# A change to a kernel

A Trainium2 kernel in raw Bass. Each change is traced through the code before it is run; then its result is given, and at the end why.

## The inputs

From the reference program:

~~~python
D_MODEL = 1024
BATCH = 1
SEQ = 1024
DEPTH = 1
DEC_BATCH = 8
DEC_SEQ = 4
PAST_LEN = 2048
PAGE_SIZE = 128
N_HEADS = 8
N_KV_HEADS = 2
HEAD_DIM = 64
Q_GROUP = N_HEADS // N_KV_HEADS
WINDOW = 128
ATTN_WIDTH = N_HEADS * HEAD_DIM
KV_WIDTH = N_KV_HEADS * HEAD_DIM
SGU_GROUPS = 4
SGU_WIDTH = D_MODEL // 2
SGU_GROUP_DIM = SGU_WIDTH // SGU_GROUPS
CHUNK = 128
N_GROUPS = 4
EXPERTS_PER_GROUP = 4
N_EXPERTS = N_GROUPS * EXPERTS_PER_GROUP
TOP_K = 2
D_EXPERT = 256
D_IN = ATTN_WIDTH + 2 * KV_WIDTH + 2 * SGU_WIDTH + 2 * D_MODEL
EPS = 1e-6
NEG_INF = -1e30
kernel_name = "hybrid_swa_sink_sgu_hmoe_step"
_drawn_inputs = setup_inputs
def setup_inputs(seed: int = 0) -> dict:
    key = jax.random.key(seed)
    ks = jax.random.split(key, 26)
    def nrm(k, shape, scale):
        return jax.random.normal(k, shape, jnp.float32) * scale
    cache_shape = (DEPTH, DEC_BATCH, WINDOW, N_KV_HEADS, HEAD_DIM)
    return {
        "x_prompt": nrm(ks[0], (BATCH, SEQ, D_MODEL), 1.0),
        "x_sample": nrm(ks[1], (DEC_BATCH, DEC_SEQ, D_MODEL), 1.0),
        "cache_k_win": nrm(ks[2], cache_shape, 1.0),
        "cache_v_win": nrm(ks[3], cache_shape, 1.0),
        "norm1_g": 1.0 + nrm(ks[4], (DEPTH, D_MODEL), 0.02),
        "w_in": nrm(ks[5], (DEPTH, D_MODEL, D_IN), D_MODEL ** -0.5),
        "q_norm_g": 1.0 + nrm(ks[6], (DEPTH, HEAD_DIM), 0.02),
        "k_norm_g": 1.0 + nrm(ks[7], (DEPTH, HEAD_DIM), 0.02),
        "attn_sinks": nrm(ks[8], (DEPTH, N_HEADS), 0.5),
        "ln_v_g": 1.0 + nrm(ks[9], (DEPTH, SGU_WIDTH), 0.02),
        "ln_v_b": nrm(ks[10], (DEPTH, SGU_WIDTH), 0.02),
        "w_spatial": nrm(ks[11], (DEPTH, SGU_GROUPS, CHUNK, CHUNK), 0.5 * CHUNK ** -0.5),
        "b_spatial": 1.0 + nrm(ks[12], (DEPTH, SGU_GROUPS, CHUNK), 0.1),
        "w_branch_a": nrm(ks[13], (DEPTH, ATTN_WIDTH, D_MODEL), ATTN_WIDTH ** -0.5),
        "w_branch_b": nrm(ks[14], (DEPTH, SGU_WIDTH, D_MODEL), SGU_WIDTH ** -0.5),
        "w_out": nrm(ks[15], (DEPTH, D_MODEL, D_MODEL), D_MODEL ** -0.5),
        "norm2_g": 1.0 + nrm(ks[16], (DEPTH, D_MODEL), 0.02),
        "w_router_group": nrm(ks[17], (DEPTH, D_MODEL, N_GROUPS), D_MODEL ** -0.5),
        "b_router_group": nrm(ks[18], (DEPTH, N_GROUPS), 0.01),
        "w_router_expert": nrm(ks[19], (DEPTH, D_MODEL, N_EXPERTS), D_MODEL ** -0.5),
        "b_router_expert": nrm(ks[20], (DEPTH, N_EXPERTS), 0.01),
        "w_exp_gate": nrm(ks[21], (DEPTH, N_EXPERTS, D_MODEL, D_EXPERT), D_MODEL ** -0.5),
        "w_exp_up": nrm(ks[22], (DEPTH, N_EXPERTS, D_MODEL, D_EXPERT), D_MODEL ** -0.5),
        "w_exp_down": nrm(ks[23], (DEPTH, N_EXPERTS, D_EXPERT, D_MODEL), D_EXPERT ** -0.5),
    }
def setup_inputs(seed=0):
    import zlib
    import numpy as np
    out = dict(_drawn_inputs(seed))
    spreads = {}
    factors = {'q_norm_g': 7.52,
     'k_norm_g': 2.701,
     'attn_sinks': 64.0,
     'ln_v_g': 24.016,
     'ln_v_b': 22.647,
     'b_router_group': 3.91,
     'b_router_expert': 12.592,
     'norm2_g': 3.42}
    for name, (base, spread) in spreads.items():
        noise = np.random.default_rng([zlib.crc32(name.encode()), seed]).standard_normal(out[name].shape)
        drawn = base * np.exp(spread * noise) if base else spread * noise
        out[name] = __import__('jax').numpy.asarray(drawn.astype(out[name].dtype))
    for name, factor in factors.items():
        out[name] = (out[name] * factor).astype(out[name].dtype)
    return out
~~~

## The kernel

This version passes the check below. Parts that the changes do not touch are left out, as marked.

~~~python
import itertools
import math
from contextlib import ExitStack
import concourse.bass as bass
from concourse import mybir
F32 = mybir.dt.float32
F32R = mybir.dt.float32r
I32 = mybir.dt.int32
ALU = mybir.AluOpType
ACT = mybir.ActivationFunctionType
AX_X = mybir.AxisListType.X
P = 128
D = 1024
KD = D // P
SEQ = 1024
DEC_B, DEC_T = 8, 4
NS = DEC_B * DEC_T
NTOK = SEQ + NS
PT = SEQ // P
NT = PT + 1
# ... lines 21 to 26 left out
SG = 4
# ... lines 28 to 33 left out
TC = NTOK // 3
EARLY = ((0,), (1,), ())
LATE = sum(len(ks) for ks in EARLY)
NG, EPG = 4, 4
NE = NG * EPG
NR = NG + NE
# ... lines 40 to 43 left out
MOST_STEPS = (2 * NTOK + NE * (SLOT - 1)) // SLOT
MOST_STEPS += MOST_STEPS % 2
# ... lines 46 to 51 stand in the diff
DMA = 16
def rows(t):
    return P if t < PT else NS
def toks(t):
    return slice(t * P, t * P + rows(t))
# ... lines 57 to 62 left out
        mm = eng.matmul(out, ll, rh, start=False, stop=last and k == nk - 1)
# ... lines 64 to 66 left out
def bank(psum, n):
    return psum[:, n, :]
# ... lines 69 to 74 left out
        self.eng, self.sem, self.n = eng, sem, 0
    def did(self, ins):
        self.n += 1
        ins.then_inc(self.sem, 1)
        self.eng.wait_ge(self.sem, self.n)
class Flow:
    def __init__(self, sem, start=2):
        self.sem, self.start = sem, start
# ... lines 83 to 86 left out
    def wait(self, eng, n):
        eng.wait_ge(self.sem, self.after(n))
# ... lines 89 to 91 left out
def attention_phase(nc, io, keep, psum):
    ident, hT, oaT = keep["ident"], (keep["hT_hi"], keep["hT_lo"]), (keep["oaT_hi"], keep["oaT_lo"])
    SK = WIN + NS
    with ExitStack() as ctx:
        def sb(name, shape, dt=F32):
            return ctx.enter_context(nc.sbuf_tensor(name, shape, dt))
# ... lines 98 to 100 left out
        def sem(name):
            keep["used"].append(keep["early_semaphores"].enter_context(nc.semaphore("a_" + name)))
            return keep["used"][-1]
# ... lines 104 to 106 left out
        _, pT_spread = brief((("ahead_of_pT", [P, SG * NTOK + 2 * KD * P]), ("pT_spread", [P, SPREAD])))
        keep["mixT"] = mixT = keep["mixing"].enter_context(nc.sbuf_tensor("mixT", [P, SG, NTOK], F32))
# ... lines 109 to 162 left out
        w_mixT_s = keep["lg"][0:NS, :, :].rearrange("p t n -> p (t n)")[:, 0:SG * NS].rearrange("p (h n) -> p h n", h=SG)
# ... lines 164 to 169 left out
        act_step, dve_step, pool_step = sem("act_step"), sem("dve_step"), sem("pool_step")
# ... lines 171 to 193 left out
        v_const_in, zeroed, blocks_in = sem("v_const_in"), sem("v_zeroed"), sem("v_blocks_in")
# ... lines 195 to 216 left out
        def _(sp):
            def load_x(t):
# ... lines 219 to 222 left out
                sp.dma_start(x_rows[0:rows(t), :], io["x"][toks(t), :]).then_inc(x_came, DMA)
            def load_xT(t):
# ... lines 225 to 228 left out
                sp.dma_start(xT_tile[t % 2][:, :, 0:rows(t)], io["xT"][:, :, toks(t)]).then_inc(xT_came[t % 2], DMA)
# ... lines 230 to 266 left out
            sp.wait_ge(zeroed, 1)
# ... lines 268 to 284 left out
            sp.dma_start(io["new_vs"].rearrange("a b t g c -> (a b t) (g c)"), vs[0:NS, PT % 2, :]).then_inc(vs_stored, DMA)
            sp.wait_ge(vs_stored, DMA)
        @block.gpsimd
        def _(pool):
# ... lines 289 to 303 left out
            def h_low(t):
                for half in range(2):
                    pool.wait_ge(h_hi_made, 2 * t + half + 1)
                    ks = slice(4 * half, 4 * half + 4)
                    pool.tensor_tensor(hT[1][:, ks, toks(t)], h_raw[:, half, :, 0:rows(t)],
                                       hT[0][:, ks, toks(t)].bitcast(F32), ALU.subtract).then_inc(h_lo_made, 1)
# ... lines 310 to 347 left out
            pool.memset(w_mixT_s[:, :, :], 0.0).then_inc(zeroed, 1)
# ... lines 349 to 354 left out
            for t in range(NT):
# ... lines 356 to 360 left out
                if t == PT - 1:
                    pool.wait_ge(vs_made, t)
                    pool.wait_ge(zeroed, 1)
                    pool.wait_ge(blocks_in, DMA * DEC_B)
                    pool.affine_select(out=w_mixT_s[:, :, :], in_=w_mixT_s[:, :, :], compare_op=ALU.is_ge, fill=0.0, base=0,
                                       pattern=[[0, SG], [1, NS]], channel_multiplier=-1).then_inc(mix_ready, 1)
# ... lines 367 to 377 left out
        def _(act):
# ... lines 379 to 383 left out
            def first_normalise():
                act.wait_ge(x_rstd, 1)
                act.activation(x_norm[:, :], x_rows, ACT.Copy, scale=xrs[:, 0:1]).then_inc(x_normed, 1)
            def diagonal(t):
# ... lines 388 to 392 left out
                act.activation(diag[0:n, 0:n], ident[0:n, 0:n], ACT.Copy, scale=xrs[0:n, t:t + 1]).then_inc(diag_made, 1)
            def h_high(t):
                for half in range(2):
                    act.wait_ge(h_scaled, 2 * t + half + 1)
                    act.activation(hT[0][:, 4 * half:4 * half + 4, toks(t)], h_raw[:, half, :, 0:rows(t)],
                                   ACT.Copy).then_inc(h_hi_made, 1)
            def copy_q(t):
# ... lines 400 to 403 left out
                act.activation(z[0:n, 0:AW], bank(psum, 0)[0:n, 0:AW], ACT.Copy).then_inc(z_copied, 1)
# ... lines 405 to 408 left out
            def copy_kv(t):
# ... lines 410 to 413 left out
                act.activation(z[0:n, AW:], bank(psum, 1)[0:n, 0:KVW], ACT.Copy).then_inc(act_step, 1)
                if t >= 4:
                    act.wait_ge(o_made, 2 * (t - 2))
                act.activation(v_ring[0:n, t % 4, :], bank(psum, 1)[0:n, KVW:2 * KVW], ACT.Copy).then_inc(z_copied, 1)
                act.wait_ge(act_step, t + 1)
                act.activation(z_sq[0:n, AW:], z[0:n, AW:], ACT.Square).then_inc(z_squared, 1)
            def copy_qT(t):
# ... lines 421 to 426 left out
                if t < PT:
                    for gp in range(2):
                        gs = slice(2 * gp, 2 * gp + 2)
                        act.activation(qT[:, gs, :], src[:, gs, :], ACT.Copy, scale=qk_gain[:, 0:1]).then_inc(qT_copied, 1)
# ... lines 431 to 443 left out
            def copy_rT(t):
# ... lines 445 to 447 left out
                act.activation(rT, bank(psum, 0), ACT.Copy).then_inc(rT_copied, 1)
            def oa_high(t):
# ... lines 450 to 455 left out
                act.activation(oaT[0][:, :, toks(t)], src.rearrange("p (k c) -> p k c", k=KE)[:, :, 0:rows(t)],
                               ACT.Copy).then_inc(oa_hi_made, 1)
            square(0)
            first_normalise()
            for n, c in enumerate(W_ORDER):
                act.wait_ge(w_in[c], DMA)
                act.activation(w_hi[:, :, c * P:(c + 1) * P], raw[c], ACT.Copy).then_inc(w_hi_made, 1)
# ... lines 463 to 467 left out
            def vs_high(c):
                act.wait_ge(vs_in[c], DMA)
                act.wait_ge(q_made, NT)
                act.activation(w_hi[:, :, c * P:(c + 1) * P], vs_raw[c], ACT.Copy).then_inc(vs_hi_made, 1)
# ... lines 472 to 523 left out
            act.activation(first_u[1][:, :, :], first_u[0][:, :, :], ACT.Copy).then_inc(first_hi_made, 1)
# ... lines 525 to 529 left out
        def _(pe):
# ... lines 531 to 589 left out
            def qk_turn(t):
# ... lines 591 to 599 left out
                pe.transpose(bank(psum, 1)[:, KT_AT:KT_AT + n], k_norm[0:n, :, :].rearrange("p k d -> p (k d)"),
                             ident[0:n, 0:n]).then_inc(qkT_made, 1)
# ... lines 602 to 769 left out
            product(pe, u_bank(psum, 0)[:, 0:TC], lambda k: (first_u[1][:, k, :], first_u[2][:, k, :]),
                    lambda k: (hT[0][:, k, 0:TC], hT[1][:, k, 0:TC]), KD).then_inc(first_made, 1)
# ... lines 772 to 774 left out
        def _(dve):
# ... lines 776 to 781 left out
            def first_h_scale():
                dve.wait_ge(first_turned, 1)
                for half in range(2):
                    ks = slice(4 * half, 4 * half + 4)
                    dve.tensor_tensor(h_raw[:, half, :, :], bank(psum, 6 + half).rearrange("p (k c) -> p k c", k=4),
                                      g1[:, ks].unsqueeze(2).broadcast_to([P, 4, P]), ALU.mult).then_inc(h_scaled, 1)
# ... lines 788 to 807 left out
            def k_scale(t):
# ... lines 809 to 812 left out
                dve.tensor_tensor(k_norm[0:n, :, :], z[0:n, AW:].rearrange("p (k d) -> p k d", d=HD),
                                  qkr[0:n, HEADS:].unsqueeze(2).broadcast_to([n, KV, HD]), ALU.mult).then_inc(k_normed, 1)
                if t == PT:
                    dve.wait_ge(k_out_stored, DMA)
                if t >= PT - 1:
                    dve.wait_ge(k_normed, t + 1)
                    dve.tensor_tensor(k_out[0:n, :, :], k_norm[0:n, :, :],
                                      k_gain[0:n, :].unsqueeze(1).broadcast_to([n, KV, HD]), ALU.mult).then_inc(k_out_made, 1)
# ... lines 821 to 854 left out
            def invert_dens(t):
# ... lines 856 to 861 left out
                dve.tensor_copy(o_sb[:, :, :, :].rearrange("p g k d -> p (g k) d"),
                                rden[:, :, :].rearrange("p a n -> p (a n)").unsqueeze(2).broadcast_to([P, HEADS, HD])).then_inc(rd_made, 1)
# ... lines 864 to 867 left out
            def oa_low(t):
                dve.wait_ge(oa_hi_made, t + 1)
                src = o_n if t < PT else bank(psum, 4)
                dve.tensor_tensor(oaT[1][:, :, toks(t)],
                                  src.rearrange("p (k c) -> p k c", k=KE)[:, :, 0:rows(t)],
                                  oaT[0][:, :, toks(t)].bitcast(F32), ALU.subtract).then_inc(oa_lo_made, 1)
# ... lines 874 to 944 left out
            def add_bias(t):
                n = rows(t)
                dve.wait_ge(mixed, t + 1)
                out, sums = mixT[:, :, toks(t)], bank(psum, 6 + t % 2).rearrange("p (h i) -> p h i", h=SG)[:, :, 0:n]
                add = b_mix[:, :, :]
                if t == PT:
                    out, sums = (a.rearrange("p h (b t) -> p h b t", b=DEC_B) for a in (out, sums))
                    add = b_mix_s[:, :, :].unsqueeze(2).broadcast_to([P, SG, DEC_B, DEC_T])
                dve.tensor_tensor(out, sums, add, ALU.add).then_inc(mix_added, 1)
# ... lines 954 to 973 left out
            dve.tensor_scalar(ntop[:, :, 0:1], top[:, 0:KV].unsqueeze(2), -1.0, None, ALU.mult).then_inc(ss_ready, 1)
# ... lines 975 to 1003 left out
def sgu_gate_phase(nc, io, keep, psum):
    first_g = keep["first_g"]
    hT, mixT, obT = (keep["hT_hi"], keep["hT_lo"]), keep["mixT"], (keep["obT_hi"], keep["obT_lo"])
    with ExitStack() as ctx:
        def sb(name, shape, dt=F32):
            return ctx.enter_context(nc.sbuf_tensor(name, shape, dt))
        def sem(name):
            return keep["semaphores"].enter_context(nc.semaphore("u_" + name))
# ... lines 1012 to 1056 left out
        def _(act):
# ... lines 1058 to 1061 left out
            def high(q, j):
                act.wait_ge(w_in[j], (q + j) * (DMA // 2))
                u_made.wait(act, 3 * q - 4)
                act.activation(weights[j][1][:, :, :], weights[j][0][:, :, :], ACT.Copy).then_inc(w_hi_made.sem, 1)
            def step(q, j):
                next_chunk(q, j, high)
                if is_last(q):
                    act.wait_ge(first_in, DMA)
                    act.activation(first_g[1][:, :, :], first_g[0][:, :, :], ACT.Copy).then_inc(first_hi_made, 1)
                for c in range(3):
# ... lines 1072 to 1076 left out
                    act.activation(obT[0][:, bass.ds(q, 1), c * TC:(c + 1) * TC], ob[:, b, :].unsqueeze(1),
                                   ACT.Copy).then_inc(hi_made.sem, 1)
            over_chunks(act, step)
        @block.tensor
        def _(pe):
            u_made.begin(pe)
            def step(q, j):
# ... lines 1084 to 1086 left out
                for c in range(3):
# ... lines 1088 to 1092 left out
                    else:
                        product(pe, u_bank(psum, c)[:, 0:TC], lambda k: (hi[:, k, :], lo[:, k, :]),
                                lambda k: (hT[0][:, k, part], hT[1][:, k, part]), KD).then_inc(u_made.sem, 1)
# ... lines 1096 to 1098 left out
            product(pe, bank(psum, gate_pair(0, 0))[:, 0:TC], lambda k: (first_g[1][:, k, :], first_g[2][:, k, :]),
                    lambda k: (hT[0][:, k, 0:TC], hT[1][:, k, 0:TC]), KD).then_inc(first_made, 1)
# ... lines 1101 to 1124 left out
def gates_phase(nc, io, keep, psum):
    hT, h2 = (keep["hT_hi"], keep["hT_lo"]), keep["h2"]
    branch = ((keep["oaT_hi"], keep["oaT_lo"]), (keep["obT_hi"], keep["obT_lo"]))
    KB = KD + KE
    with ExitStack() as ctx:
        def sb(name, shape, dt=F32):
            return ctx.enter_context(nc.sbuf_tensor(name, shape, dt))
        def sem(name):
            return keep["semaphores"].enter_context(nc.semaphore("g_" + name))
# ... lines 1134 to 1158 left out
        def _(sp):
            def load(q, d, ab):
                if not is_first(q):
                    w_hi_made.wait(sp, q - 1)
                    w_lo_made.wait(sp, q - 1)
                    sp.dma_start(w_raw[:, :, :].rearrange("p k c -> p (k c)").unsqueeze(1),
# ... lines 1165 to 1170 left out
        def _(act):
            w_hi_made.begin(act)
            gated.begin(act)
            def weights(q, ab):
                act.wait_ge(w_in, DMA * q)
                made.wait(act, 3 * q - 4)
                act.activation(split(q, ab)[0][:, :, :], w_raw[:, :, :], ACT.Copy).then_inc(w_hi_made.sem, 1)
            def first_out():
                act.wait_ge(out_in, DMA)
                made.wait(act, 3 * 2 * KD - 4)
                act.activation(keep["first_o"][0], w_raw[:, 0:KD, :], ACT.Copy).then_inc(w_hi_made.sem, 1)
# ... lines 1182 to 1196 left out
            def h2_high(k):
                act.activation(hT[0][:, k, :], h2[:, k, :], ACT.Copy).then_inc(h2_hi, 1)
# ... lines 1199 to 1201 left out
        def _(pe):
            made.begin(pe)
            def step(q, d, ab):
# ... lines 1205 to 1208 left out
                def of_hidden(c):
                    part = slice(c * TC, (c + 1) * TC)
                    return product(pe, bank(psum, gate_pair(ab, c))[:, 0:TC], lambda k: (hi[:, k, :], lo[:, k, :]),
                                   lambda k: (hT[0][:, k, part], hT[1][:, k, part]), KD)
# ... lines 1213 to 1234 left out
        def _(dve):
# ... lines 1236 to 1247 left out
            def step(q, d, ab):
# ... lines 1249 to 1254 left out
                for c in range(3):
                    u = 3 * q + c
                    if is_last(q):
                        for k in EARLY[c]:
                            dve.wait_ge(h2_hi, k + 1)
                            dve.tensor_tensor(hT[1][:, k, :], h2[:, k, :], hT[0][:, k, :].bitcast(F32), ALU.subtract).then_inc(h2_lo, 1)
# ... lines 1261 to 1264 left out
                    dve.tensor_tensor(out, bank(psum, gate_pair(ab, c) + 1)[:, 0:TC].unsqueeze(1), gate[:, (ab + c) % 2, :].unsqueeze(1),
# ... lines 1266 to 1271 left out
def wait(eng, sem, n):
    if n > 0:
        eng.wait_ge(sem, n)
def routing_constants(nc, stack):
    def sb(name, shape, dt=F32):
        return stack.enter_context(nc.sbuf_tensor("c_" + name, shape, dt))
    return {"lower": sb("lower", [P, P]), "shares": sb("shares", [P, P]), "slots": sb("slots", [P, P]),
            "steps": sb("steps", [P, EVEN]), "whole_steps": sb("whole_steps", [P, EVEN]), "prio": sb("prio", [P, NT, EPG]),
            "number": sb("number", [P, NT]), "spare": sb("spare", [P, 1]), "zeros": sb("zeros", [P, P]),
            "minus_half": sb("minus_half", [P, NT]), "starts": sb("starts", [P, NE, NT + 1]),
# ... lines 1282 to 1288 stand in the diff
    gather_at, scatter_at, step_plan = keep["gather_at"], keep["scatter_at"], keep["step_plan"]
    gu_raw = gu_flat.rearrange("p b (k n) -> p b k n", k=KD)
# ... lines 1291 to 1294 left out
    with ExitStack() as ctx:
        def sb(name, shape, dt=F32):
# ... lines 1297 to 1303 stand in the diff
            return merging.enter_context(nc.sbuf_tensor(name, shape, dt))
        w_raw = brief_sb("o_w_raw", [P, 2, KD, P])
        w_hi, w_lo = brief_sb("o_w_hi", [P, 2, KD, P], F32R), brief_sb("o_w_lo", [P, 2, KD, P], F32R)
        xT = brief_sb("xT_chunk", [P, 2, NTOK])
        g2_rows, squares = brief_sb("g2_rows", [P, D]), brief_sb("squares", [P, NT, P])
        yT = brief_sb("yT", [P, 2, NTOK])
        merging.close()
        dn_hi, dn_lo = sb("x_dn_hi", [P, 2, KF * D], F32R), sb("x_dn_lo", [P, 2, KF * D], F32R)
        sb("behind_dn", [P, 3 * 2 * KD * P + 2 * NTOK - 4 * KF * D])
# ... lines 1313 to 1315 left out
        sb("behind_xT", [P, 2 * NTOK - 2 * KD * P])
        hT_flat = [h[:, :, :].rearrange("p k n -> p (k n)") for h in hT]
        gu_hi, gu_lo = (h[:, 0:2 * KD * 2 * DE].rearrange("p (b k n) -> p b k n", b=2, k=KD) for h in hT_flat)
        hidT_hi, hidT_lo = (h[:, 2 * KD * 2 * DE:2 * KD * 2 * DE + KF * P].rearrange("p (k c) -> p k c", k=KF) for h in hT_flat)
        token_room = yT[:, :, :].rearrange("p b n -> p (b n)")
        routed_floats = [0]
        def brief(shape, dt=F32):
# ... lines 1323 to 1325 left out
            part = token_room[:, at:at + n]
# ... lines 1327 to 1330 left out
        logits = brief([NT, NR])
        eq, pick = brief([NT, NG + 1, EPG]), brief([NT, NG + 1, EPG])
        chosen = brief([2, NT, NE])
        before, g_exp = brief([NE, NT + 1]), brief([NT, NG])
        assert routed_floats[0] == KD * P
        yss, r2 = brief([NT]), brief([NT])
        assert routed_floats[0] <= NTOK
# ... lines 1338 to 1341 left out
        wts = brief([2, NT])
        step_at = brief([NE + 1])
# ... lines 1344 to 1349 stand in the diff
        factors = y_behind[:, 2 * NT * (P + EVEN) + PLANNED * NE:][:, 0:4 * NT * EVEN].rearrange("p (n t v s) -> p n t v s", n=2, t=NT, v=2)
        hot = y_behind[:, 2 * NT * (P + EVEN) + PLANNED * NE + 4 * NT * EVEN:][:, 0:2 * NT * EVEN].rearrange("p (n t s) -> p n t s", n=2, t=NT)
# ... lines 1352 to 1355 left out
        const_in = sem("const_in")
        w_in, x_in = [sem("w_in_even"), sem("w_in_odd")], [sem("x_in_even"), sem("x_in_odd")]
        h2_hi, h2_lo, w_r_made, zeroed = sem("h2_hi"), sem("h2_lo"), sem("w_r_made"), sem("zeroed")
# ... lines 1359 to 1368 stand in the diff
        g_shifted, g_exped, e_shifted, e_exped = sem("g_shifted"), sem("g_exped"), sem("e_shifted"), sem("e_exped")
        sums_ready, sums_made, found_made = sem("sums_ready"), sem("sums_made"), sem("found_made")
# ... lines 1371 to 1414 left out
        def _(sp):
# ... lines 1416 to 1421 left out
            def store(d):
                sp.wait_ge(y_copied, d + 1)
                sp.wait_ge(y_rest, d + 1)
                sp.dma_start(io["y"][0:SEQ, chunk(d)].rearrange("(t p) c -> p t c", p=P),
                             y[:, 0:PT, chunk(d)]).then_inc(keep["stored"], DMA)
                sp.wait_ge(gained, d + 1)
                sp.dma_start(io["hn"][0:SEQ, chunk(d)].rearrange("(t p) c -> p t c", p=P),
                             squares[:, 0:PT, :]).then_inc(keep["hn_stored"], DMA)
                sp.dma_start(io["hn"][SEQ:NTOK, chunk(d)], squares[0:NS, PT, :]).then_inc(keep["hn_stored"], DMA)
            load_w(1)
# ... lines 1432 to 1438 stand in the diff
            sp.wait_ge(zeros_made, 1)
            sp.dma_start(io["y"][NTOK:NTOK + SLOT, :].rearrange("n (k c) -> n k c", c=P),
                         consts["zeros"][:, :].unsqueeze(1).broadcast_to([P, KD, P])).then_inc(keep["stored"], DMA)
# ... lines 1442 to 1472 left out
            sp.dma_start(io["y"][SEQ:NTOK, :], y[0:NS, PT, :]).then_inc(keep["stored"], DMA)
# ... lines 1474 to 1488 left out
        def _(pool):
            step = Step(pool, pool_step)
# ... lines 1491 to 1496 stand in the diff
            did(pool.memset(c["lower"][:, :], 1.0 / SLOT))
            did(pool.affine_select(out=c["lower"][:, :], in_=c["lower"][:, :], compare_op=ALU.is_ge, fill=0.0, base=-1,
# ... lines 1499 to 1505 left out
            did(pool.iota(c["spare"][:, :], [[1, 1]], base=NTOK + 1, channel_multiplier=1, **kw))
            for q in range(NS, P, 32):
# ... lines 1508 to 1514 left out
            pool.memset(c["plan"][:, :, :], 0.0).then_inc(constants_made, 1)
# ... lines 1516 to 1519 left out
            pool.tensor_tensor(r2[:, :], yss[:, :], consts["minus_half"][:, :], ALU.pow).then_inc(rooted, 1)
            def gather(s, r):
# ... lines 1522 to 1524 left out
                pool.indirect_dma_start(xg[:, r, :], None, io["hn"], bass.IndirectOffsetOnAxis(take_at[:, r:r + 1], 0),
                                        bounds_check=NTOK - 1, oob_is_err=False).then_inc(gathered[r], DMA)
            def scatter(s, j):
# ... lines 1528 to 1533 left out
                pool.indirect_dma_start(io["y"], bass.IndirectOffsetOnAxis(put_at[:, j:j + 1], 0), out[:, j, :], None,
                                        bounds_check=NTOK - 1, oob_is_err=False, compute_op=ALU.add).then_inc(added, DMA)
# ... lines 1536 to 1539 left out
            def last(used):
# ... lines 1541 to 1546 left out
                pool.indirect_dma_start(io["y"], bass.IndirectOffsetOnAxis(last_at[:, 0:1], 0), last_out, None,
                                        bounds_check=NTOK - 1, oob_is_err=False, compute_op=ALU.add).then_inc(added, DMA)
# ... lines 1549 to 1567 left out
        def _(act):
            def weights(d):
                act.wait_ge(w_in[d % 2], DMA * ((d + 1) // 2))
                wait(act, made, 3 * (d - 1))
                act.activation(w_hi[:, d % 2], w_raw[:, d % 2], ACT.Copy).then_inc(w_hi_made, 1)
            def keep_y(d):
# ... lines 1574 to 1579 left out
                for b, t0, t1 in BANKS[0:2]:
                    ins = act.activation(y[:, t0:t1, chunk(d)], bank(psum, 5 + b).rearrange("p (t c) -> p t c", c=P), ACT.Copy)
                ins.then_inc(y_copied, 1)
            for k in range(LATE, KD):
                act.activation(hT[0][:, k, :], h2[:, k, :], ACT.Copy).then_inc(h2_hi, 1)
            for f in (gu_hi_made, dn_hi_made, xT_hi_made, silu_made, hidT_hi_made, out_made):
                f.begin(act)
            def up_high(n, half):
                buf, ks = (n % 2 if isinstance(n, int) else bass.ds(n % 2, 1)), slice(half * KH, (half + 1) * KH)
                act.activation(gu_hi[:, buf, ks], gu_raw[:, buf, ks], ACT.Copy).then_inc(gu_hi_made.sem, 1)
            for d in range(KD):
                if d + 1 < KD:
                    weights(d + 1)
                if d == KD - 1:
                    act.wait_ge(gu_landed, 2)
                    act.wait_ge(front_made, 1)
# ... lines 1596 to 1598 left out
            act.wait_ge(front_made, 2)
            up_high(0, 1)
            def keep_last_y():
                act.wait_ge(turned_first, 1)
                act.wait_ge(routed, KD - 1)
                for t in range(ACT_TILES):
                    if t == 4:
                        act.wait_ge(turned, KD)
# ... lines 1607 to 1612 stand in the diff
                ins.then_inc(y_copied, 1)
            keep_last_y()
            act.wait_ge(made, 3 * KD)
            up_high(1, 0)
            def down_high(n):
                buf = n % 2 if isinstance(n, int) else bass.ds(n % 2, 1)
                act.wait_ge(dn_landed, n + 1)
                act.activation(dn_hi[:, buf], dn_raw[:, buf], ACT.Copy).then_inc(dn_hi_made.sem, 1)
            def tokens_high(s, j):
                up_made.wait(act, s - 2)
                for half in range(2):
                    xT_made.wait(act, 2 * s + half)
                    act.activation(xT_hi[:, j, half * KH:(half + 1) * KH, :].rearrange("p k c -> p (k c)"),
                                   bank(psum, half), ACT.Copy).then_inc(xT_hi_made.sem, 1)
            def hidden_high(s):
                hidT_made.wait(act, s)
                down_made.wait(act, s - 1)
                act.activation(hidT_hi[:, :, :].rearrange("p k c -> p (k c)"), bank(psum, 4)[:, 0:DE], ACT.Copy).then_inc(hidT_hi_made.sem, 1)
            def evict(s, row):
                down_made.wait(act, s)
                add_turn.wait(act, s - 1)
                act.activation(row, psum[:, 5:7, :].rearrange("p a c -> p (a c)"), ACT.Copy).then_inc(out_made.sem, 1)
# ... lines 1635 to 1663 left out
            act.activation(slot_wr[:, :, :], bank(psum, 7)[:, 0:2 * EVEN].rearrange("p (a s) -> p a s", a=2)[:, :, 0:PLANNED],
                           ACT.Copy).then_inc(slots_made, 1)
# ... lines 1666 to 1669 left out
        def _(pe):
# ... lines 1671 to 1673 left out
            def term(d, c, k, first, last):
                part = slice(c * TC, (c + 1) * TC)
                hi, lo = split(d)
                return product(pe, out_bank(d, c)[:, 0:TC], lambda _: (hi[:, k, :], lo[:, k, :]),
                               lambda _: (hT[0][:, k, part], hT[1][:, k, part]), 1, first, last)
# ... lines 1679 to 1683 left out
            def back(d):
# ... lines 1685 to 1688 left out
                for b, t0, t1 in LAST_BANKS if d == KD - 1 else BANKS:
                    for t in range(t0, t1):
                        n = rows(t)
                        if d == KD - 1 and t == TILES_FIRST:
                            pe.wait_ge(evicted, 3 * (d + 1))
                        mm = pe.transpose(bank(psum, 5 + b)[0:n, (t - t0) * P:(t - t0 + 1) * P], yT[:, j, toks(t)], ident[:, :])
                    if d == KD - 1 and b == 0:
# ... lines 1696 to 1706 stand in the diff
                    mm = term(0, c, k, k == 0, k == KD - 1)
                    if k == KD - 1:
# ... lines 1709 to 1716 left out
            for half in range(2):
# ... lines 1718 to 1721 left out
                mm.then_inc(front_made, 1)
                if half == 0:
                    back(KD - 2)
            for c in range(3):
                for k in range(KH, KD):
# ... lines 1727 to 1732 stand in the diff
                pe.wait_ge(gathered[r], times(s, r))
                for half in range(2):
                    xT_lo_made.wait(pe, 2 * s - 2 + half)
                    for k in range(KH):
                        ks = slice((half * KH + k) * P, (half * KH + k + 1) * P)
                        mm = pe.transpose(bank(psum, half)[:, k * P:(k + 1) * P], xg[:, r, ks], ident[:, :])
# ... lines 1739 to 1751 left out
            def hidden_turn(s):
                hid_made.wait(pe, s)
                hidT_lo_made.wait(pe, s - 1)
                for f in range(KF):
                    mm = pe.transpose(bank(psum, 4)[:, f * P:(f + 1) * P], hid[:, f * P:(f + 1) * P], ident[:, :])
# ... lines 1757 to 1777 left out
            def stay_warm(n, b=4):
                for _ in range(n):
                    pe.matmul(bank(psum, b)[:, 0:P], ident[:, :], ident[:, :], start=True, stop=True)
            def find(n, t0, t1, start, stop):
                for t in range(t0, t1):
                    mm = pe.matmul(bank(psum, 4)[:, 0:EVEN], in_slot[:, n, t, :], in_step[:, n, t, :], start=start and t == t0,
                                   stop=stop and t == t1 - 1)
                return mm
            pe.wait_ge(rooted, 1)
            stay_warm(16)
            pe.wait_ge(sums_ready, 1)
            width = NE * (NT + 1)
            pe.matmul(bank(psum, 0)[:, 0:width], consts["lower"][:, :], consts["marks"][:, 1:1 + width], start=True, stop=False)
            pe.matmul(bank(psum, 0)[:, 0:width], consts["shares"][:, :], before[:, :, :].rearrange("p e t -> p (e t)"),
                      start=False, stop=True).then_inc(sums_made, 1)
            stay_warm(20)
# ... lines 1794 to 1797 left out
            stay_warm(6, 5)
# ... lines 1799 to 1811 left out
            stay_warm(7, 5)
# ... lines 1813 to 1819 left out
        def _(dve):
# ... lines 1821 to 1824 left out
            def evict(d, c):
                part = slice(c * TC, (c + 1) * TC)
                dve.wait_ge(made, 3 * d + c + 1)
                if c == 0:
                    dve.wait_ge(x_in[d % 2], DMA * (d // 2 + 1))
                    wait(dve, routed, d - 1)
                dve.tensor_tensor(yT[:, d % 2, part], out_bank(d, c)[:, 0:TC], xT[:, d % 2, part], ALU.add).then_inc(evicted, 1)
# ... lines 1832 to 1843 stand in the diff
                wait(dve, gained, d)
                wait(dve, keep["hn_stored"], 2 * DMA * d)
                dve.tensor_tensor(squares[0:NS, PT, :], y[0:NS, PT, chunk(d)], y[0:NS, PT, chunk(d)], ALU.mult).then_inc(sample_squared, 1)
# ... lines 1847 to 1849 left out
            def gain(d):
                dve.wait_ge(y_copied, d + 1)
                dve.wait_ge(summed, d + 1)
                dve.tensor_tensor(squares[:, :, :], y[:, :, chunk(d)], g2_rows[:, chunk(d)].unsqueeze(1).broadcast_to([P, NT, P]),
# ... lines 1854 to 1859 left out
            for f in (gu_lo_made, dn_lo_made, xT_lo_made, hid_made, hidT_lo_made):
                f.begin(dve)
# ... lines 1862 to 1878 stand in the diff
                if d + 1 < KD:
                    if d > 0:
                        weights(d + 1)
                    evict(d, 0)
                    if d > 0:
# ... lines 1884 to 1890 stand in the diff
                    up_low(0, 1)
                    evict(d, 0)
# ... lines 1893 to 1897 left out
            dve.tensor_copy(y[0:NS, PT, chunk(KD - 1)], last[0:NS, PT - ACT_TILES]).then_inc(y_rest, 1)
            dve.wait_ge(y_rest, KD)
            dve.wait_ge(last_kept, 1)
            dve.wait_ge(constants_made, 1)
            for t in range(ACT_TILES, NT):
                n = rows(t)
# ... lines 1904 to 1907 left out
            def tt(out, a, b, op):
                did(dve.tensor_tensor(out, a, b, op))
            def over_last(a, n):
                return a.unsqueeze(2).broadcast_to([P, a.shape[1], n])
# ... lines 1912 to 1914 left out
                dve.tensor_tensor(dn_lo[:, buf], dn_raw[:, buf], dn_hi[:, buf].bitcast(F32), ALU.subtract).then_inc(dn_lo_made.sem, 1)
            dve.wait_ge(squared, KD)
# ... lines 1917 to 1928 stand in the diff
            f_logits = logits[:, :, :].rearrange("p t (g e) -> p (t g) e", e=EPG)
            f_top = top5[:, :, :].rearrange("p t g -> p (t g)")
            did(dve.tensor_reduce(f_top, f_logits, AX_X, ALU.max))
            tt(f_eq, f_logits, over_last(f_top, EPG), ALU.is_equal)
            tt(eq[:, :, :, :], eq[:, :, :, :], prio, ALU.mult)
            did(dve.tensor_reduce(pr_top[:, :], f_eq, AX_X, ALU.max))
            did(dve.scalar_tensor_tensor(f_pick, f_eq, 0.5, over_last(pr_top[:, :], EPG), ALU.max, ALU.is_equal))
# ... lines 1936 to 1938 left out
            tt(f_eq, f_eq, over_last(f_second, EPG), ALU.is_equal)
            tt(eq[:, :, :, :], eq[:, :, :, :], prio, ALU.mult)
            did(dve.tensor_reduce(pr_top[:, :], f_eq, AX_X, ALU.max))
            tt(f_eq, f_eq, over_last(pr_top[:, :], EPG), ALU.is_equal)
            g_pick = pick[:, :, 0, :]
            for n, picks in enumerate((pick, eq)):
                tt(chosen[:, n, :, :].rearrange("p t (e g) -> p t g e", g=NG), picks[:, :, 1:, :],
                   g_pick.unsqueeze(3).broadcast_to([P, NT, NG, EPG]), ALU.mult)
            marks = consts["marks"][:, 0:NE * (NT + 1)].rearrange("p (e t) -> p e t", e=NE)
            tt(marks[:, :, 1:NT + 1], *(chosen[:, n, :, :].rearrange("p t e -> p e t") for n in range(2)), ALU.add)
            dve.tensor_tensor_scan(before[:, :, :].rearrange("p e t -> p (e t)"), consts["starts"][:, :, :].rearrange("p e t -> p (e t)"),
                                   consts["marks"][:, 0:NE * (NT + 1)], 0.0, ALU.mult, ALU.add).then_inc(sums_ready, 1)
            dve.tensor_tensor(g_exp[:, :, :], logits[:, :, 0:NG], over_last(top5[:, :, 0], NG), ALU.subtract).then_inc(g_shifted, 1)
            tt(e_gap[:, :, :], second[:, :, 1:], top5[:, :, 1:], ALU.subtract)
            tt(e_gap[:, :, :], e_gap[:, :, :], g_pick, ALU.mult)
            dve.tensor_reduce(ratio[:, :], e_gap[:, :, :], AX_X, ALU.add).then_inc(e_shifted, 1)
            dve.wait_ge(sums_made, 1)
            sums = bank(psum, 0)[:, 0:NE * (NT + 1)].rearrange("p (e t) -> p e t", e=NE)
            used_steps = consts["used"][:, 1:]
            did(dve.tensor_scalar(used_steps, sums[:, :, NT], MIDDLE, WHOLE, ALU.add, ALU.add))
            did(dve.tensor_scalar(used_steps, used_steps, -WHOLE, 1.0, ALU.add, ALU.max))
            did(dve.tensor_tensor_scan(step_at[:, :], consts["each"][:, :], consts["used"][:, :], -MIDDLE, ALU.mult, ALU.add))
            tt(place[:, :, :], sums[:, :, 0:NT], over_last(step_at[:, 0:NE], NT), ALU.add)
            tt(chosen[:, :, :, :], chosen[:, :, :, :],
               place[:, :, :].rearrange("p e t -> p t e").unsqueeze(1).broadcast_to([P, 2, NT, NE]), ALU.mult)
# ... lines 1964 to 1969 left out
            whole_steps = consts["whole_steps"][:, :].unsqueeze(1).broadcast_to([P, NT, EVEN])
            for n in range(2):
                tt(hot[:, n, :, :], whole_steps, over_last(slot_hi[:, n, :], EVEN), ALU.is_equal)
                dve.tensor_tensor(in_step[:, n, :, :], hot[:, n, :, :], over_last(consts["number"][:, :], EVEN),
# ... lines 1974 to 1977 left out
                dve.tensor_tensor(in_slot[:, n, 0:tiles, :], consts["slots"][:, :].unsqueeze(1).broadcast_to([P, tiles, P]),
                                  over_last(slot_lo[:, n, 0:tiles], P), ALU.is_equal).then_inc(pairs_made, 1)
# ... lines 1980 to 1983 left out
            tt(wts[:, 0, :], wts[:, 0, :], g_sum[:, :], ALU.mult)
# ... lines 1985 to 1988 left out
            tt(wts[:, 0, :], wts[:, 0, :], r2[:, :], ALU.mult)
            tt(wts[:, 1, :], wts[:, 0, :], ratio[:, :], ALU.mult)
            for n in range(2):
                for v, value in enumerate((wts[:, n, :], r2[:, :])):
                    dve.tensor_tensor(factors[:, n, :, v, :], hot[:, n, :, :], over_last(value, EVEN), ALU.mult).then_inc(factors_made, 1)
# ... lines 1994 to 2001 left out
            tt(empty[:, :], empty[:, :], number, ALU.add)
            did(dve.tensor_scalar(scatter_at[:, :], empty[:, :], -1.0, None, ALU.add))
            step_end, plan_f = step_at[:, 1:], consts["plan"]
            tt(ended[:, :, :], step_end.unsqueeze(1).broadcast_to([P, PLANNED, NE]),
               consts["steps"][:, 0:PLANNED].unsqueeze(2).broadcast_to([P, PLANNED, NE]), ALU.is_le)
# ... lines 2007 to 2009 left out
            tt(is_new[:, 0:PLANNED - 1], expert_f[:, 1:PLANNED], expert_f[:, 0:PLANNED - 1], ALU.is_gt)
# ... lines 2011 to 2050 left out
def hybrid_layer(nc, io):
    with ExitStack() as ctx:
        def sb(stack, name, shape, dt=F32):
            return stack.enter_context(nc.sbuf_tensor(name, shape, dt))
        ctx.enter_context(nc.allow_non_contiguous_dma(reason="small per-row constants"))
        psum = ctx.enter_context(nc.psum_tensor("psum", [P, 8, 512], F32))
        keep = {"ident": sb(ctx, "ident", [P, P]), "semaphores": ctx}
# ... lines 2058 to 2061 left out
        keep["lg"] = sb(ctx, "lg", [P, NT, NR])
# ... lines 2063 to 2104 left out
def kernel(**inputs):
# ... lines 2106 to 2135 left out
    w_router = np.concatenate([np.asarray(inputs["w_router_group"])[0], np.asarray(inputs["w_router_expert"])[0]], axis=1)
# ... lines 2137 to 2144 left out
    io = {}
# ... lines 2146 to 2149 left out
        io[name] = nc.dram_tensor("out_" + name, shape, F32, kind="ExternalOutput").ap()
# ... lines 2151 to 2156 left out
~~~

## The check

Each version is built for the chip and then run in the instruction-level simulator with its race detector on. The run must end, and the outputs must be finite and agree with the reference within bounds. A version can fail by a data race, a semaphore race, a deadlock, NaN or inf, wrong values, a read of memory that it has not written, or a refusal by the build. The simulator fills memory that was never written with NaN and refuses most reads of bytes that still belong to an earlier tile.

## Change 1, to the kernel above

~~~diff
--- before.py
+++ after.py
@@ -46,6 +46,10 @@
 PLANNED = MOST_STEPS + 5
 EVEN = PLANNED + PLANNED % 2
 SMALL = KD + 2 + HD + HEADS + KV
+QUAD = 32
+QUADS = P // QUAD
+QTOK = SEQ // QUADS
+QT = QTOK // P
 WHOLE = 1.5 * (1 << 23)
 MIDDLE = (SLOT - 1) / (2 * SLOT)
 FAR = 1 << 20
@@ -1282,7 +1286,7 @@
             "marks": sb("marks", [P, NE * (NT + 1) + 1]), "each": sb("each", [P, NE + 1]), "used": sb("used", [P, NE + 1]),
             "plan": sb("plan", [P, 2, PLANNED + 1])}
 def merge_moe_phase(nc, io, keep, psum):
-    hT, ident, y, lg = (keep["hT_hi"], keep["hT_lo"]), keep["ident"], keep["y"], keep["lg"]
+    hT, ident, y = (keep["hT_hi"], keep["hT_lo"]), keep["ident"], keep["y"]
     h2 = keep["h2"]
     gu_flat, dn_raw = keep["gu_raw"], keep["dn_raw"]
     bias, consts, slot_wr = keep["bias"], keep["consts"], keep["slot_wr"]
@@ -1297,7 +1301,9 @@
             return ctx.enter_context(nc.sbuf_tensor(name, shape, dt))
         def sem(name):
             return keep["semaphores"].enter_context(nc.semaphore("x_" + name))
-        g2, w_r = sb("g2_t", [P, KD]), sb("w_router", [P, KD, NR])
+        g2 = sb("g2_t", [P, KD])
+        w_r_flat = keep["lg"][:, :, :].rearrange("p t n -> p (t n)")
+        w_r = w_r_flat[:, 0:KD * NR].rearrange("p (k n) -> p k n", k=KD)
         square_sums = keep["square_sums"]
         merging = ExitStack()
         def brief_sb(name, shape, dt=F32):
@@ -1344,6 +1350,7 @@
         slot, slot_hi, slot_lo = brief([2, NT]), brief([2, NT]), brief([2, NT])
         empty, expert_f, is_new = brief([PLANNED]), brief([PLANNED]), brief([PLANNED])
         assert routed_floats[0] <= 2 * NTOK
+        lgT = token_room[:, NTOK:NTOK + QTOK]
         y_behind = y[:, RING - 1:, :].rearrange("p t c -> p (t c)")
         in_slot, in_step = keep["in_slot"], keep["in_step"]
         ended = y_behind[:, 2 * NT * (P + EVEN):2 * NT * (P + EVEN) + PLANNED * NE].rearrange("p (s e) -> p s e", e=NE)
@@ -1359,10 +1366,10 @@
         w_hi_made, w_lo_made = sem("w_hi_made"), sem("w_lo_made")
         made, evicted = sem("made"), sem("evicted")
         turned, routed = sem("turned"), sem("routed")
-        logits_added, constants_made, front_made = sem("logits_added"), sem("constants_made"), sem("front_made")
+        lgT_copied, lg_turned, constants_made, front_made = sem("lgT_copied"), sem("lg_turned"), sem("constants_made"), sem("front_made")
         turned_first, last_kept = sem("turned_first"), sem("last_kept")
         y_copied, y_rest, squared, summed = sem("y_copied"), sem("y_rest"), sem("squared"), sem("summed")
-        pool_step, zeros_made = sem("pool_step"), sem("zeros_made")
+        pool_step, zeros_made, w_r_zeroed = sem("pool_step"), sem("zeros_made"), sem("w_r_zeroed")
         sample_squared, gained = sem("sample_squared"), sem("gained")
         stored, hn_stored, gu_in, dn_in = keep["stored"], keep["hn_stored"], keep["gu_in"], keep["dn_in"]
         dve_step, meaned, rooted = sem("dve_step"), sem("meaned"), sem("rooted")
@@ -1432,7 +1439,7 @@
             load_x(0)
             sp.dma_start(g2[:, :], io["norm2_t"]).then_inc(const_in, DMA)
             sp.dma_start(g2_rows[:, :], io["norm2_g"][0].partition_broadcast(P)).then_inc(const_in, DMA)
-            sp.dma_start(w_r[:, :, :], io["w_router"]).then_inc(const_in, DMA)
+            sp.dma_start(w_r, io["w_router"]).then_inc(const_in, DMA)
             sp.dma_start(bias[:, :], io["b_router"].partition_broadcast(P)).then_inc(const_in, DMA)
             load_w(2)
             load_x(1)
@@ -1491,6 +1498,7 @@
             did = step.did
             c = consts
             kw = dict(allow_small_or_imprecise_dtypes=True)
+            pool.memset(w_r_flat[:, KD * NR:], 0.0).then_inc(w_r_zeroed, 1)
             pool.memset(c["zeros"][:, :], 0.0).then_inc(zeros_made, 1)
             did(pool.memset(c["minus_half"][:, :], -0.5))
             did(pool.memset(c["shares"][:, :], 1.0 / SLOT))
@@ -1607,6 +1615,8 @@
                     ins = act.activation(yT[:, KD % 2, t * P:(t + 1) * P], bank(psum, 5 + t // 4)[:, t % 4 * P:(t % 4 + 1) * P], ACT.Square,
                                          accum_out=square_sums[:, t, KD - 1:KD])
                 ins.then_inc(squared, 1)
+                act.wait_ge(routed, KD)
+                act.activation(lgT, bank(psum, 3)[:, 0:QTOK], ACT.Copy).then_inc(lgT_copied, 1)
                 for b, t0, t1 in LAST_BANKS[0:2]:
                     ins = act.activation(y[:, t0:t1, chunk(KD - 1)],
                                          bank(psum, 5 + b).rearrange("p (t c) -> p t c", c=P)[:, 0:t1 - t0], ACT.Copy)
@@ -1696,11 +1706,17 @@
                         mm.then_inc(turned_first, 1)
                 mm.then_inc(turned, 1)
                 pe.wait_ge(w_r_made, 1)
-                wait(pe, logits_added, d)
-                for t in range(NT):
-                    mm = pe.matmul(bank(psum, 3)[0:rows(t), t * NR:(t + 1) * NR], yT[:, j, toks(t)], w_r[:, d, :],
-                                   start=True, stop=True)
-                mm.then_inc(routed, 1)
+                wait(pe, w_r_zeroed, 1)
+                for q in range(QUADS):
+                    pe.matmul(bank(psum, 3)[q * QUAD:(q + 1) * QUAD, 0:QTOK], w_r_flat[:, d * NR:d * NR + QUAD], yT[:, j, q * QTOK:(q + 1) * QTOK],
+                              start=d == 0, stop=d == KD - 1)
+                pe.matmul(bank(psum, 4)[0:NS, 0:NR], yT[:, j, toks(PT)], w_r[:, d, :], start=d == 0,
+                          stop=d == KD - 1).then_inc(routed, 1)
+            def logits_turn():
+                pe.wait_ge(lgT_copied, 1)
+                for h in range(QT):
+                    mm = pe.transpose(bank(psum, 3)[:, QTOK + h * P:QTOK + (h + 1) * P], lgT[:, h * P:(h + 1) * P], ident[:, :])
+                mm.then_inc(lg_turned, 1)
             for k in range(KD):
                 wait(pe, h2_lo, k - LATE + 1)
                 for c in range(3):
@@ -1727,6 +1743,7 @@
                     mm = term(KD - 1, c, k, False, k == KD - 1)
                 mm.then_inc(made, 1)
             back(KD - 1)
+            logits_turn()
             for f in (xT_made, up_made, hidT_made, down_made):
                 f.begin(pe)
             def token_turn(s, r):
@@ -1832,12 +1849,6 @@
             def rest(d):
                 dve.wait_ge(turned, d + 1)
                 dve.tensor_copy(y[0:NS, PT, chunk(d)], bank(psum, 7)[0:NS, 0:P]).then_inc(y_rest, 1)
-            def add_logits(d):
-                dve.wait_ge(routed, d + 1)
-                wait(dve, logits_added, d)
-                sums = bank(psum, 3)[:, 0:NT * NR].rearrange("p (t r) -> p t r", r=NR)
-                dve.tensor_tensor(lg[:, 0:PT, :], lg[:, 0:PT, :], sums[:, 0:PT], ALU.add)
-                dve.tensor_tensor(lg[0:NS, PT, :], lg[0:NS, PT, :], sums[0:NS, PT], ALU.add).then_inc(logits_added, 1)
             def sum_squares(d):
                 dve.wait_ge(y_rest, d + 1)
                 wait(dve, summed, d)
@@ -1862,17 +1873,15 @@
             for k in range(LATE, KD):
                 dve.wait_ge(h2_hi, k - LATE + 1)
                 dve.tensor_tensor(hT[1][:, k, :], h2[:, k, :], hT[0][:, k, :].bitcast(F32), ALU.subtract).then_inc(h2_lo, 1)
-            dve.memset(lg[:, :, :], 0.0).then_inc(zeroed, 1)
             dve.memset(y[:, PT, :], 0.0).then_inc(zeroed, 1)
             dve.wait_ge(const_in, DMA * 4)
-            dve.tensor_tensor(w_r[:, :, :], w_r[:, :, :], g2[:, :].unsqueeze(2).broadcast_to([P, KD, NR]), ALU.mult).then_inc(w_r_made, 1)
+            dve.tensor_tensor(w_r, w_r, g2[:, :].unsqueeze(2).broadcast_to([P, KD, NR]), ALU.mult).then_inc(w_r_made, 1)
             weights(1)
             dve.wait_ge(made, 3)
             dve.memset(squares[:, PT, :], 0.0).then_inc(zeroed, 1)
-            dve.wait_ge(zeroed, 3)
+            dve.wait_ge(zeroed, 2)
             def keep_up(d):
                 rest(d)
-                add_logits(d)
                 sum_squares(d)
                 gain(d)
             for d in range(KD):
@@ -1884,7 +1893,6 @@
                         keep_up(d - 1)
                 else:
                     rest(d - 1)
-                    add_logits(d - 1)
                     up_low(0, 0)
                     sum_squares(d - 1)
                     gain(d - 1)
@@ -1917,12 +1925,16 @@
             dve.wait_ge(summed, KD)
             did(dve.tensor_reduce(yss[:, :], square_sums[:, :, :], AX_X, ALU.add))
             dve.tensor_scalar(yss[:, :], yss[:, :], 1.0 / D, EPS, ALU.mult, ALU.add).then_inc(meaned, 1)
-            add_logits(KD - 1)
+            did(dve.memset(logits[:, PT, :], 0.0))
             dve.wait_ge(keep["hn_stored"], 2 * DMA * (KD - 1))
             gain(KD - 1)
-            dve.wait_ge(logits_added, KD)
             dve.wait_ge(rooted, 1)
-            tt(logits[:, :, :], lg[:, :, :], over_last(r2[:, :], NR), ALU.mult)
+            dve.wait_ge(routed, KD)
+            tt(logits[0:NS, PT, :], bank(psum, 4)[0:NS, 0:NR], r2[0:NS, PT:NT].broadcast_to([NS, NR]), ALU.mult)
+            dve.wait_ge(lg_turned, 1)
+            tt(logits[:, 0:PT, :].rearrange("p (q h) r -> p q h r", h=QT),
+               bank(psum, 3)[:, QTOK:2 * QTOK].rearrange("p (h q r) -> p q h r", h=QT, r=QUAD)[:, :, :, 0:NR],
+               r2[:, 0:PT].rearrange("p (q h) -> p q h", h=QT).unsqueeze(3).broadcast_to([P, QUADS, QT, NR]), ALU.mult)
             tt(logits[:, :, :], logits[:, :, :], bias[:, :].unsqueeze(1).broadcast_to([P, NT, NR]), ALU.add)
             f_eq, f_pick = (a[:, :, :, :].rearrange("p t g e -> p (t g) e") for a in (eq, pick))
             prio = consts["prio"][:, :, :].unsqueeze(2).broadcast_to([P, NT, NG + 1, EPG])
~~~

### Trace

1. The hunks in order.
 - Constants: QUAD=32, QUADS=4, QTOK=256, QT=2.
 - `lg` loses its old use in the merge phase, and `w_r` becomes a view of the first 160 floats of `keep["lg"]` (9*20 = 180 floats per partition).
 - `lgT` is `token_room[:, NTOK:NTOK + QTOK]`.
 - `logits_added` goes; `lgT_copied`, `lg_turned` and `w_r_zeroed` come.
 - SP loads `w_r` into the view.
 - Pool clears `w_r_flat[:, KD * NR:]`.
 - ACT copies bank 3 columns 0:256 to `lgT`.
 - PE accumulates router logits over d in bank 3 (four quadrants) and in bank 4 `[0:NS, 0:NR]`, then `logits_turn` transposes into bank 3 columns 256:512.
 - DVE loses `add_logits` and the `lg` memset, waits `zeroed` at 2, and forms `logits` from banks 4 and 3.

2. Does the 32-wide weight slice stay inside initialised memory? For d=0 it is columns 0:32, for d=3 it is 60:92, for d=7 it is 140:172. Columns 0:160 come from the DMA and the DVE multiply, and PE waits `w_r_made`. Columns 160:180 come from the Pool memset, and PE has `wait(pe, w_r_zeroed, 1)`. The 12 surplus columns hold either the next chunk's weights or zeros, all finite, and produce rows 20..31 of each quadrant. The final read takes `[:, :, :, 0:NR]`, which drops them. Closed.

3. Can the DMA, the Pool memset and the DVE multiply conflict in `lg`? The DMA fills columns 0:160, the memset 160:180, so they are disjoint. DVE multiplies in place after `dve.wait_ge(const_in, DMA * 4)`, and four printed DMAs still feed that count: `g2`, `g2_rows`, `w_r`, `bias`. The old memset of `lg`, which would have erased the weights, is removed. The earlier occupant `w_mixT_s` belongs to the attention phase; the phase boundary's lines are left out.

4. Is the bank 3 accumulation sound? For q=0 the output is partitions 0:32, for q=1 32:64, for q=3 96:128, each 256 columns (1 KiB). `start=d == 0` is set once per quadrant. The Trainium skill's PSUM page says the region cleared is bank by written quadrant, so the four groups do not clear one another. The tile position for output partition 96 is one of the allowed 0/32/64/96. The moving slice `yT[:, j, q*256:(q+1)*256]` ends at 1024 for q=3. Shapes close. Whether `out_bank(d, c)` ever names bank 3 or 4 cannot be seen, since its definition is left out.

5. Is `lgT` safe on top of `yT`? `token_room[:, NTOK:NTOK+256]` is `yT[:, 1, 0:256]`, which is the slot j=7%2=1 that PE reads for d=7. ACT first waits `routed` at KD=8. That increment sits on the last sample matmul of d=7, behind the transposes and quadrant matmuls on PE, and matmuls complete in program order. So PE has finished with the slot. ACT's own squares go to `yT[:, KD % 2, ...]`, which is slot 0. Later DVE tiles such as `wts` may share those bytes, but DVE computes weights from `logits`, behind `dve.wait_ge(lg_turned, 1)`, by which time PE has read `lgT`. Closed as far as printed lines reach.

6. Does the transpose give the right layout? `lgT[q*32+r, h*128+c]` is expert column r of token q*256+h*128+c, which is tile 2q+h. After transposing, column h*128+q*32+r of partition c holds it. DVE reads "p (h q r) -> p q h r" against "p (q h) r" for `logits`, and `r2` the same way. These agree. ACT's read of bank 3 ends before `lgT_copied`, which PE waits for before writing bank 3 again. DVE waits `lg_turned`. Closed.

7. Is there a cycle among the new waits? ACT needs `routed` 8, which `back(KD - 1)` posts before `logits_turn` waits for ACT. The `evicted`, `turned` and `w_r_made` inputs come from earlier work. DVE's `routed` and `lg_turned` waits come after the `meaned` increment, so `rooted` does not depend on them. No cycle appears.

8. Who else touches bank 4 while the sample logits are there? The last accumulation is in `back(KD - 1)`, d=7, and posts `routed` 8. The reader on DVE is:
`dve.wait_ge(rooted, 1)`, `dve.wait_ge(routed, KD)`, `tt(logits[0:NS, PT, :], bank(psum, 4)[0:NS, 0:NR], ...)`.
On PE after `logits_turn()` the printed sequence includes:
`pe.wait_ge(rooted, 1)`, `stay_warm(16)`, `pe.wait_ge(sums_ready, 1)`.
The definition is `def stay_warm(n, b=4)`, with `pe.matmul(bank(psum, b)[:, 0:P], ident[:, :], ident[:, :], start=True, stop=True)`. So sixteen matmuls write bank 4, all 128 partitions, columns 0:128, over the sample logits in partitions 0:32, columns 0:20. The diff does not change this function or call.

9. Does anything order the DVE read before those matmuls? PE's waits ahead of them are `lgT_copied` (ACT) and `rooted` (Pool). `rooted` follows `meaned`, which DVE posts before the memset of `logits[:, PT]`, before `gain(KD - 1)`, and before the bank 4 read. ACT's copy depends on `routed`, not on this read. The first printed DVE signal after the read that PE waits on is `sums_ready`, and `stay_warm(16)` comes before that wait. DVE in turn waits `lg_turned` only after the read, and `lg_turned` precedes the warm-up on PE in any case. So the read and the sixteen writes are unordered.

10. Which effect is likely? Once `rooted` rises, PE can begin writing while DVE still has the `hn_stored` wait and `gain(KD - 1)` or is reading. Either identity values replace the logits, or PE and DVE touch the same bank and quadrant together, which the PSUM page names a collision that hardware does not arbitrate. The identity values are finite, so NaN is not the expected symptom; wrong routing of the 32 sample tokens would be the numeric one.

11. Remaining places. `zeroed` keeps two printed memset increments in this phase and the wait is 2. `r2[0:NS, PT:NT]` is a [32,1] column broadcast to [32,20]. Each DVE product has one PSUM input. The `logits[:, PT]` memset follows `squared` and `summed`, so ACT's scratch squares there are done. No other fault is shown.

12. Forecast: the layout, quadrant accumulation and reuse of `lg` and `yT` hold. The unordered pair is the bank 4 read by DVE against `stay_warm(16)` on PE, present on every schedule as a missing ordering. Wrong values would follow from it, but the race detector meets the pair itself, so a data race ranks first.

Verdict before the run: it fails with a data race (chance of passing: 4 in 100).

### Result

The version failed with a data race.

~~~text
PsumBankConflict: PSUM bank conflict (core 0): DVE READ(psum) and the earlier PE WRITE(psum) both use PSUM bank 4, partitions 0-31, and nothing orders them: the earlier instruction is PE instruction #3845 and engine DVE is only synchronized with PE instructions through #3834.
Prior Instruction I-6841 :  PE Matmult out=[dt.float32@psum_set+2048:[[4096, 128], [1, 128]]] in=[dt.float32@ident_set:[[128, 128], [1, 128]], dt.float32@ident_set:[[128, 128], [1, 128]]] start_tensor_calc=True stop_tensor_calc=True tile_size=(128, 128) tile_position=(0, 0) 
Current Instruction I-8717 : DVE TensorTensor wait:S[x_routed]>=8 out=[dt.float32@yT_set+160:[[2112, 32], [1, 20]]] in=[dt.float32@psum_set+2048:[[4096, 32], [1, 20]], dt.float32@yT_set+1041:[[2112, 32], [0, 20]]] op=AluOpType.mult  update:S[x_dve_step]++1
~~~

## Trying a fix

Steps 8 and 9 found this fault: DVE I-8717 reads the sample logits in bank 4; PE I-6841 (#3845) is one of `stay_warm(16)`, unordered beyond #3834. The warm-up needs a free bank: bank 0, which the sums matmul overwrites next. Waiting for DVE instead would defeat warming.

~~~diff
--- before.py
+++ after.py
@@ -1802,5 +1802,5 @@
                 return mm
             pe.wait_ge(rooted, 1)
-            stay_warm(16)
+            stay_warm(16, 0)
             pe.wait_ge(sums_ready, 1)
             width = NE * (NT + 1)
~~~

Bank 4 then stays untouched until `stay_warm(20)`, behind `sums_ready`, which DVE posts after its read. In bank 0, DVE evictions precede `meaned` and so `rooted`; the sums matmul follows on PE with `start=True`. No count or space changes. The risks are a left-out reader of bank 0, a left-out `out_bank` that names bank 4, or wrong logits that the race hid; success is likelier. Chance of passing: 85 in 100.

The patched version passed the check.

The run confirms that bank 0 takes the warm-up without a fault in the simulator; it was not run on a chip. The patch cures the fault, adds no wait and gives up no part of the change. "would defeat warming" overstates: a wait for the read would only start the warm-up later, still before `sums_ready`. That bank 0 is free rested partly on `out_bank`, which is left out.

## Why change 1 failed

The deciding rule is the Trainium skill's PSUM page's: accesses by two engines must be ordered per bank and quadrant, whatever columns they touch. Before the change, the logits went through bank 3 into `lg`, and no printed DVE read of bank 4 stood beside the warm-up. The fault is real on a chip too: a colliding read mostly returns wrong data with an error, and a warm-up that comes first replaces the logits with identity values.

The trace in hindsight. The forecast was right. Steps 8 and 9 decided it, and both hold: the default `b=4`, and the absence of any wait that ties `stay_warm(16)` to the DVE read.

The doubt in step 4 about `out_bank` and the phase boundary in step 3 rested on left-out lines. The pass of the patched version, which differs only in the warm-up's bank, settles both for the simulator. Step 5 was closed only "as far as printed lines reach", and the same pass covers it. The trace named no second fault, and the run of the patched version showed none.

To carry over. When a change leaves a result in a PSUM bank for a later read by another engine, list every access that an engine other than the reader makes to the same quadrants of that bank, dummy warm-up matmuls with a default bank argument included, and find what orders each one against the read.
